# A change to a kernel

A Trainium2 kernel in raw Bass. Each change is traced through the code before it is run; then its result is given, and at the end why.

## The inputs

From the reference program:

~~~python
D_MODEL = 1024
BATCH = 1
SEQ = 512
DEPTH = 2
N_MIXERS = 2
N_META = 16
N_HEADS = 8
HEAD_DIM = D_MODEL // (2 * N_HEADS)
V_DIM = 2 * HEAD_DIM
CONV_WIDTH = 3
CONV_GROUPS = 8
D_FF = 4 * D_MODEL
Q_BLOCK = 128
RMS_EPS = 1e-6
N_ATTN_LAYERS = (DEPTH + 1) // 2
N_CONV_LAYERS = DEPTH // 2
DEPTH_2 = 1
CHUNK = 64
D_MIX = D_MODEL
D_POOL = D_MIX // 2
POOL_WINDOWS = (2, 4, 8, 16)
N_POOL_GROUPS = len(POOL_WINDOWS)
POOL_GROUP = D_POOL // N_POOL_GROUPS
D_RWKV = D_MIX - D_POOL
RWKV_HEAD = 64
N_RWKV_HEADS = D_RWKV // RWKV_HEAD
DECAY_LORA = 64
AAA_LORA = 64
D_SHIFT = 3 * D_RWKV + DECAY_LORA + AAA_LORA
D_IN = 2 * D_POOL + D_SHIFT + D_RWKV
NORM_EPS = 1e-6
GN_EPS = 64e-5
_drawn_inputs = setup_inputs
def setup_inputs(seed=0):
    out = dict(first_inputs(seed))
    for name, value in second_inputs(seed + 1).items():
        if name != "x":
            out[name + "_2"] = value
    return out
def setup_inputs(seed=0):
    import zlib
    import numpy as np
    out = dict(_drawn_inputs(seed))
    spreads = {}
    factors = {'pool_scale_2': 7.931,
     'a0_2': 6.386,
     'k_k_2': 21.71,
     'k_a_2': 3.415,
     'gn_gain_2': 6.109,
     'gn_bias_2': 28.195}
    for name, (base, spread) in spreads.items():
        noise = np.random.default_rng([zlib.crc32(name.encode()), seed]).standard_normal(out[name].shape)
        drawn = base * np.exp(spread * noise) if base else spread * noise
        out[name] = __import__('jax').numpy.asarray(drawn.astype(out[name].dtype))
    for name, factor in factors.items():
        out[name] = (out[name] * factor).astype(out[name].dtype)
    return out
~~~

## The kernel

This version passes the check below. Parts that the changes do not touch are left out, as marked.

~~~python
from contextlib import ExitStack
import math
import numpy as np
import concourse.bass as bass
from concourse import mybir
F32 = mybir.dt.float32
F32R = mybir.dt.float32r
ACT = mybir.ActivationFunctionType
ALU = mybir.AluOpType
P = 128
D = 1024
KT = D // P
META, SEQ = 16, 512
# ... lines 14 to 32 left out
C_BLK = C_DIST + TOK
# ... lines 34 to 41 left out
PAIRS = 4
# ... lines 43 to 54 left out
def part(cols, half=None):
    return where(cols)[0] if half is None else [where(cols)[0][half]]
def block_part(cols, half=None):
# ... lines 58 to 60 left out
    return [[(*cols, BANK, 2 * BANK)], [(cols[0], SPLIT, BANK, mid)], [(SPLIT, cols[1], mid, 2 * BANK)]][
        0 if half is None else half + 1]
# ... lines 63 to 82 left out
def held(cols, j, half):
    w = cols[1] - cols[0]
    first = SPLIT - cols[0]
    if half is None:
# ... lines 87 to 90 left out
def program(nc, xT, vecs, consts, mats, weights, out):
    NBLK = weights.shape[0]
    with ExitStack() as whole:
# ... lines 94 to 162 left out
        BK = sb("BK", [P, PAIRS, NCH, 2, CH], F32, second)
        bonus = sb("bonus", [P, PAIRS, SEQ], F32, second)
        g_end = sb("g_end", [P, PAIRS, NCH], F32, second)
# ... lines 166 to 168 left out
        sgs, avs = (sg[:], sq[:, 1, 0:SEQ]), (av[:], sq[:, 0, 0:SEQ])
# ... lines 170 to 175 left out
        PV = whole.enter_context(nc.psum_tensor("PV", [P, BANK], F32))
# ... lines 177 to 205 left out
        def S(name):
            if name not in sems:
                sems[name] = sem(name)
            return sems[name]
        def bank(n):
            return (G[0][:, 0:BANK], G[0][:, BANK:], G[1][:, 0:BANK], G[1][:, BANK:], ST[:, 0:BANK], ST[:, BANK:],
                    PO[:], PV[:])[n]
# ... lines 213 to 271 left out
        Z_SLOT = [0] + [i + p for p in range(PAIRS) for i in (1, 5, 9)]
        def feature_step(j):
            p, i = divmod(j - 2, 5)
            return (p, i) if j >= 2 and p < PAIRS else (None, None)
        START = [("gram", 0), ("gram", 1), ("lm", 0), ("lm", 1)]
# ... lines 277 to 283 left out
        def woven():
            tails = {n + str(g): (n, g) for n, g in TAIL}
            starts = {n + str(g): (n, g) for n, g in START}
            steps = [(system_, 0, *t) for t in START]
            for p in range(PAIRS):
                for word in PERIOD:
                    if word in tails:
                        q = p - 2 if word in LATE else p - 1
                        if q >= 0:
                            steps.append((tail_, q, *tails[word]))
                    elif word in starts:
                        if p + 1 < PAIRS:
                            steps.append((system_, p + 1, *starts[word]))
                    else:
                        steps.append((system_, p, word[:-1], int(word[-1])))
                    if p == 0 and word in MIXES:
                        steps.append((mix_, MIXES[word], "mix", 0))
            other = [(tail_, PAIRS - 2, *tails[word]) for word in LATE] + [(tail_, PAIRS - 1, *t) for t in TAIL]
# ... lines 302 to 307 left out
            return steps, ends + [(out_, j, "out", 0) for j in range(n, O2_EARLY)]
        system_, tail_, mix_, out_ = range(4)
        STEPS, ENDS = woven()
# ... lines 311 to 349 left out
        def _(pool):
# ... lines 351 to 365 left out
            pool.wait_ge(S("BK_ready"), 4 * PAIRS)
# ... lines 367 to 396 left out
        def _(act):
# ... lines 398 to 432 left out
            def post_squares(b0, i, cols, layer, n):
# ... lines 434 to 442 left out
                def half_square_of(j, half):
# ... lines 444 to 449 left out
                    if before is not None:
# ... lines 451 to 573 left out
            for s in range(TURNS):
# ... lines 575 to 585 left out
                if s % 3 == 1 and turned_head(s) is not None:
# ... lines 587 to 628 left out
            for j in range(25):
# ... lines 630 to 634 left out
                if i == 0:
# ... lines 636 to 638 left out
                    nc.scalar.activation(sgs[p % 2], bank(4), ACT.Sigmoid, bias=col(V_W0, p)).then_inc(S("sg_ready"), 1)
# ... lines 640 to 647 left out
                    nc.scalar.activation(kn[:], bank(6), ACT.Sqrt).then_inc(S("kn_ready"), 1)
                    act.wait_ge(S("cp_ready"), p + 1)
                    nc.scalar.activation(Gt[:], cs[:], ACT.Exp, scale=-DECAY).then_inc(S("Gt_ready"), 1)
                    nc.scalar.activation(Gi[:], cs[:], ACT.Exp, scale=DECAY).then_inc(S("Gi_ready"), 1)
                    nc.scalar.activation(Gp[:], Gp[:], ACT.Exp, scale=-DECAY).then_inc(S("Gp_ready"), 1)
                for n in {20: range(4), 21: (4,), 22: (5,), 23: (6,), 24: (7,)}.get(j, ()):
                    act.wait_ge(tile_out, B_IN2 + 18 + n)
                    nc.scalar.activation(gate[:, n], gate[:, n], ACT.Silu).then_inc(S("gate_ready"), 1)
            def copy_out(need, n, done, dst, src):
                act.wait_ge(S(need), n)
                nc.scalar.activation(dst, src, ACT.Copy).then_inc(S(done), 1)
            def system(p, name, g):
                n2 = 2 * p + g + 1
                if name == "turn":
                    act.wait_ge(S("rv_turned"), p + 1)
                    for x in range(2):
                        nc.scalar.activation(UV[p % 2][x][ROW[1 - x]], chunks(bank(0))[ROW[1 - x]], ACT.Copy)\
                            .then_inc(S("vt_out"), 1)
                    copy_out("at_turned", p + 1, "at_out", at_, chunks(bank(1)))
                elif name == "D2":
                    copy_out("d2_ready", n2, "d2_out", PB2[:, g].rearrange("p k c t -> p (k c t)"), bank(2 + g))
                elif name == "bk":
                    for x in range(2):
                        copy_out("bk_turned", p + 1, "bk_out", BKt[p % 2][x][:], chunks(bank(x)))
                elif name == "D4":
                    copy_out("d4_ready", n2, "d4_out", PB4[:, g].rearrange("p k c t -> p (k c t)"), bank(2 + g))
                elif name == "D8":
                    copy_out("d8_ready", n2, "d8_out", B8[:, HALF[g]], chunks(bank(2 + g)[:, 0:4 * CH]))
                elif name == "td":
                    copy_out("td_ready", n2, "td_out", PB2[:, g, 0], chunks(bank(4 + g)[:, 0:4 * CH]))
                    if g == 1:
                        copy_out("w_ready", p + 1, "w_out", Wm, chunks(bank(0)))
                elif name == "ht":
                    copy_out("ht_ready", n2, "ht_out", B8[:, HALF[g]], chunks(bank(4 + g)[:, 0:4 * CH]))
                elif name == "q":
                    copy_out("q_ready", p + 1, "q_out", BK[:, p, :, 0, :], chunks(bank(4)))
                elif name == "pt":
                    copy_out("pt_ready", p + 1, "pt_out", BK[:, p, :, 1, :], chunks(bank(5)))
            def tail(p, name, c):
                if name == "y":
                    copy_out("y_ready", p + 1, "yt_out", gn_y, bank(7))
                elif name == "sq":
                    act.wait_ge(S("yc_ready"), p + 1)
                    nc.scalar.activation(gn_sd, gn_c, ACT.Square).then_inc(S("ysq_ready"), 1)
                elif name == "sd":
                    act.wait_ge(S("var_ready"), p + 1)
                    nc.scalar.activation(gn_sd, bank(7), ACT.Sqrt, scale=1.0 / HD, bias=eps_t[:, 1:2])\
                        .then_inc(S("sd_ready"), 1)
            def last_high(k):
                if k < 4:
                    act.wait_ge(S("ya_ready"), k + 1)
                else:
                    act.wait_ge(S("yb_ready"), k - 3)
                src = zu[:, k, PAD:] if k < 4 else z[:, 1 + k, 1:]
# ... lines 702 to 712 stand in the diff
                        b = B_O2 + n // KT + 4
                        split(b, b % 4)
            last_high(KT - 1)
            for j in range(KT):
                act.wait_ge(tile_out, B_O2 + j + 1)
                if j >= 2:
                    act.wait_ge(psq_added, POST_ADD * 4 + j - 1)
                nc.scalar.activation(sq[:, j % 2, 0:SEQ], hres[:, j, META:], ACT.Square).then_inc(psq_ready, 1)
                if j - 1 in BESIDE:
                    nc.scalar.activation(hres[:, j - 1, META:], hres[:, j - 1, META:], ACT.Copy, scale=col(V_FG, j - 1))\
                        .then_inc(S("rstd_copied"), 1)
            act.wait_ge(post_sum, 9)
            nc.scalar.activation(rms[:, 0:4], G[0][:, 0:4], ACT.Sqrt, scale=1.0 / D, bias=eps_t[:, 0:1]).then_inc(rms_ready, 1)
            act.wait_ge(S("rstd_spread"), 2)
            nc.scalar.activation(t1[:, 0, 0:SEQ], G[1][:, 0:BANK], ACT.Copy).then_inc(S("rstd_copied"), 1)
        @block.vector
        def _(dve):
            def stat_recip(s, cols, half=None):
                c = tokens(cols, half)
                dve.wait_ge(rms_ready, stat_count(s, half))
                nc.vector.reciprocal(rstd[:, s % 2, c], rms[:, c]).then_inc(rstd_ready, 1)
            def low_x(f, layer, n, k, cols, half=None):
                c = tokens(cols, half)
                dve.wait_ge(x_hi, x_base(f) + KT * (half or 0) + k + 1)
                hi, lo = (x2h, x2l) if layer == 2 else (xh, xl)
                o = tokens(cols, half, META) if layer == 2 else c
                nc.vector.scalar_tensor_tensor(lo[:, k, o], hres[:, k, c], gain(layer, n, k), hi[:, k, o].bitcast(F32),
                                               ALU.mult, ALU.subtract).then_inc(x_ready, 1)
            def add_square(i, j, cols, half=None):
                c = tokens(cols, half, cols[0])
                dve.wait_ge(psq_ready, POST_SQ * i + half_square(j, half))
                if j == 0:
                    nc.vector.tensor_copy(acc[:, c], sq[:, 0, c]).then_inc(psq_added, 1)
                else:
                    dve.wait_ge(psq_added, POST_ADD * i + half_added(j, half) - 1)
                    nc.vector.tensor_tensor(acc[:, c], acc[:, c], sq[:, j % 2, c], ALU.add).then_inc(psq_added, 1)
            def tile_to_m(j, acc_of, c, pos, before, count):
                mt = tile(m, j, c)
                if before is None:
                    nc.vector.tensor_copy(mt, acc_of[:, pos]).then_inc(count, 1)
                else:
                    dve.wait_ge(tile_out, j + (before + 1))
                    nc.vector.tensor_tensor(mt, acc_of[:, pos], mt, ALU.add).then_inc(count, 1)
            def out_tiles(b0, cols, before):
                def body(b, j, s):
                    dve.wait_ge(block_done, b + 1)
                    tile_to_m(j, G[s % 2], slice(0, cols[1] - cols[0]), block_slice(cols), before, tile_out)
                blocks(dve, b0, 8, body)
            def low_w(b):
                dve.wait_ge(hi_ready, b + 1)
                nc.vector.tensor_tensor(wlo[:, b % 4], raw[:, b % 2], whi[:, b % 4].bitcast(F32), ALU.subtract)\
                    .then_inc(lo_ready, 1)
            def last_tiles(i, b0, cols, before, norm, pre):
                s = 2 * i + 1
# ... lines 767 to 925 left out
            for s in range(TURNS):
# ... lines 927 to 932 left out
                if s % 3 == 1 and turned_head(s) is not None:
# ... lines 934 to 972 left out
                    last = nc.vector.scalar_tensor_tensor(conv_tiles(j)[r][:, o], ps, 1.0,
                                                          rstd[:, 0, NEED[0] + o.start:NEED[0] + o.stop],
                                                          ALU.mult, ALU.mult)
                last.then_inc(tile_out, 1)
            for n in range(HELD):
                conv_tile(n)
            for j in range(KT):
                for n in range(max(HELD, 3 * j), 3 * j + 3):
                    conv_tile(n)
                own, gate_in, gated = conv_tiles(j)
                dve.wait_ge(tile_out, B_CI + 3 * j + 3)
                taps = [vec[:, V_CONV + CW * j + i:V_CONV + CW * j + i + 1] for i in range(CW)]
                nc.vector.tensor_tensor(gated, gated, gate_in, ALU.mult).then_inc(conv_step, 1)
                dve.wait_ge(conv_step, 5 * j + 1)
                y = m[:, j, 2:2 + SEQ]
                nc.vector.tensor_scalar(y, gated[:, 0:SEQ], taps[0], None, ALU.mult).then_inc(conv_step, 1)
                dve.wait_ge(conv_step, 5 * j + 2)
                for i in (1, 2):
                    nc.vector.scalar_tensor_tensor(y, gated[:, i:i + SEQ], taps[i], y, ALU.mult, ALU.add)\
                        .then_inc(conv_step, 1)
                    dve.wait_ge(conv_step, 5 * j + 2 + i)
                nc.vector.tensor_tensor(y, y, own[:, 2:2 + SEQ], ALU.mult).then_inc(conv_step, 1)
                dve.wait_ge(conv_step, 5 * j + 5)
                dve.wait_ge(a_hi, 40 + j + 1)
                nc.vector.tensor_tensor(al[1][:, j, 0:SEQ], y, ah[1][:, j, 0:SEQ].bitcast(F32), ALU.subtract)\
                    .then_inc(a_ready, 1)
            last_tiles(2, B_CO, OUT, None, (1, 1), (1, 2))
            mlp(1, OUT, 6)
            last_tiles(3, B_MLP[1] + DOWN[3], OUT, B_MLP[1] + DOWN[2], (1, 3), (2, 0))
            dve.wait_ge(con2_loaded, 16)
            nc.vector.memset(z[:, :, 0:1], 0.0).then_inc(S("pads_set"), 1)
            nc.vector.memset(zu[:, :, 0:PAD], 0.0).then_inc(S("pads_set"), 1)
            nc.vector.memset(t1[:, :, 0:PAD], 0.0).then_inc(S("pads_set"), 1)
            dve.wait_ge(S("pads_set"), 3)
            def input_tile(j):
                b = B_IN2 + j
                dst = z[:, Z_SLOT[j], 1:] if j < 13 else zu[:, j - 13, PAD:] if j < 17 else gate[:, j - 17]
                dve.wait_ge(block_done, b + 1)
                for ps, _ in held_tile(j, b, OUT):
                    nc.vector.scalar_tensor_tensor(dst, ps, 1.0, rstd[:, 0, META:], ALU.mult, ALU.mult).then_inc(tile_out, 1)
            for j in range(HELD):
                input_tile(j)
            for j in range(25):
                b = B_IN2 + j
                if j >= HELD:
                    input_tile(j)
                if 1 <= j <= 13:
                    i = j - 1
                    zi = z[:, Z_SLOT[i]]
                    dve.wait_ge(tile_out, b)
                    if i >= 2:
                        dve.wait_ge(S("shifted"), i - 1)
                    nc.vector.tensor_tensor(t1[:, i % 2, PAD:], zi[:, 0:SEQ], zi[:, 1:], ALU.subtract)\
                        .then_inc(S("shift_step"), 1)
                    dve.wait_ge(S("shift_step"), i + 1)
# ... lines 1028 to 1035 stand in the diff
                    continue
                zk, zr = z[:, 1 + p, 1:], z[:, 5 + p, 1:]
                if i == 1:
                    dve.wait_ge(S("sg_ready"), p + 1)
                    nc.vector.tensor_tensor_scan(cs[:], con[:, C_RESET:C_RESET + SEQ], sgs[p % 2], 0.0, ALU.mult, ALU.add)\
                        .then_inc(S("cs_ready"), 1)
                    dve.wait_ge(S("cs_ready"), p + 1)
                    nc.vector.tensor_tensor(Gp[:], cs[:], sgs[p % 2], ALU.subtract).then_inc(S("cp_ready"), 1)
                    dve.wait_ge(S("av_ready"), p + 1)
                    dve.wait_ge(S("cp_ready"), p + 1)
                    nc.vector.tensor_scalar(sgs[p % 2], avs[p % 2], 1.0, col(V_KA, p), ALU.subtract, ALU.mult)\
                        .then_inc(S("ka_ready"), 1)
                    dve.wait_ge(S("ka_ready"), p + 1)
                    dve.wait_ge(S("shifted"), 3 * p + 2)
                    nc.vector.scalar_tensor_tensor(k2[:], sgs[p % 2], 1.0, zk, ALU.add, ALU.mult).then_inc(S("k2_ready"), 1)
                elif i == 2:
                    dve.wait_ge(S("kn_ready"), p + 1)
                    nc.vector.tensor_scalar(kn[:], kn[:], 1e-12, None, ALU.max).then_inc(S("km_ready"), 1)
                    dve.wait_ge(S("km_ready"), p + 1)
                    nc.vector.reciprocal(kn[:], kn[:]).then_inc(S("kr_ready"), 1)
                elif i == 3:
                    dve.wait_ge(S("Gp_ready"), p + 1)
                    dve.wait_ge(S("k2_ready"), p + 1)
                    dve.wait_ge(S("shifted"), 3 * p + 3)
                    nc.vector.scalar_tensor_tensor(sgs[p % 2], zr, col(V_RK, p), k2[:], ALU.mult, ALU.mult)\
                        .then_inc(S("rk_ready"), 1)
                    dve.wait_ge(S("kr_ready"), p + 1)
                    nc.vector.scalar_tensor_tensor(cs[:], zk, col(V_KK, p), kn[:], ALU.mult, ALU.mult)\
                        .then_inc(S("kk_ready"), 1)
                    nc.vector.tensor_tensor(zr, zr, Gt[:], ALU.mult).then_inc(S("R_ready"), 1)
                    dve.wait_ge(S("kk_ready"), p + 1)
                    nc.vector.scalar_tensor_tensor(zk, cs[:], -1.0, Gp[:], ALU.mult, ALU.mult).then_inc(S("al_ready"), 1)
                    nc.vector.tensor_tensor(avs[p % 2], cs[:], avs[p % 2], ALU.mult).then_inc(S("bb_ready"), 1)
                elif i == 4:
                    nc.vector.tensor_copy(g_end[:, p], chunks(Gt[:])[:, :, CH - 1]).then_inc(S("end_ready"), 1)
                    dve.wait_ge(S("bb_ready"), p + 1)
                    dve.wait_ge(S("R_ready"), p + 1)
                    dve.wait_ge(S("al_ready"), p + 1)
                    for x in range(2):
                        r = ROW[x]
                        nc.vector.tensor_tensor(BK[r, p, :, x, :], chunks(avs[p % 2][r]), chunks(Gi[r]), ALU.mult)\
                            .then_inc(S("BK_ready"), 1)
                        nc.vector.tensor_tensor(BK[r, p, :, 1 - x, :], chunks(k2[r]), chunks(Gi[r]), ALU.mult)\
                            .then_inc(S("BK_ready"), 1)
            def mask(c0):
                return con[:, c0:c0 + CH].unsqueeze(1).to_broadcast([P, 4, CH])
            def system(p, name, k):
                n2 = 2 * p + k + 1
                def add_out(need, dst, base, based, done):
                    dve.wait_ge(S(need), n2)
                    dve.wait_ge(S(based), n2)
                    nc.vector.tensor_tensor(dst, chunks(bank(4 + k)[:, 0:4 * CH]), base[:, HALF[k]], ALU.add)\
                        .then_inc(S(done), 1)
                if name == "gram":
                    dve.wait_ge(S("gram_ready"), n2)
# ... lines 1091 to 1118 left out
                elif name == "z2":
                    add_out("z2_ready", Zb[:, HALF[k]], Yb, "y4_out", "z2_out")
                elif name == "z3":
                    add_out("z3_ready", Ya[:, HALF[k]], Yb, "y4_out", "z3_out")
            def tail(p, name, c):
                U = UV[p % 2]
                if name == "u":
                    if c == 0:
                        dve.wait_ge(S("q_out"), p + 1)
                        for x in range(2):
                            nc.vector.tensor_copy(U[x][ROW[x], 0, :], BK[ROW[x], p, 0, 0, :]).then_inc(S("u_out"), 1)
                        return
                    if c < NCH - 1:
                        dve.wait_ge(S("s_out"), (NCH - 1) * p + c)
                        nc.vector.tensor_scalar(Sg[:], state(p, c), g_end[:, p, c:c + 1], None, ALU.mult)\
                            .then_inc(S("sg_out"), 1)
                    dve.wait_ge(S("u_ready"), (NCH - 1) * p + c)
                    for x in range(2):
                        nc.vector.tensor_tensor(U[x][ROW[x], c, :], bank(6)[ROW[x], 0:CH], BK[ROW[x], p, c, 0, :], ALU.add)\
                            .then_inc(S("u_out"), 1)
                elif name == "s":
                    end = g_end[:, p, c:c + 1]
                    dve.wait_ge(S("s_ready"), (NCH - 1) * p + c + 1)
                    if c == 0:
                        nc.vector.tensor_scalar(state(p, 1), bank(6)[:, CH:2 * CH], end, None, ALU.mult)\
                            .then_inc(S("s_out"), 1)
                    else:
                        dve.wait_ge(S("sg_out"), (NCH - 2) * p + c)
                        nc.vector.scalar_tensor_tensor(state(p, c + 1), bank(6)[:, CH:2 * CH], end, Sg[:], ALU.mult, ALU.add)\
                            .then_inc(S("s_out"), 1)
                elif name == "mu":
                    dve.wait_ge(S("yt_out"), p + 1)
                    dve.wait_ge(S("mu_ready"), p + 1)
                    nc.vector.scalar_tensor_tensor(gn_c, bank(7), -1.0 / HD, gn_y, ALU.mult, ALU.add)\
                        .then_inc(S("yc_ready"), 1)
                elif name == "norm":
                    if c < 4:
                        if c == 0:
                            dve.wait_ge(S("sd_ready"), p + 1)
                        q = slice(P * c, P * c + P)
                        nc.vector.reciprocal(gn_y[:, q], gn_sd[:, q]).then_inc(S("rs_ready"), 1)
                    elif c == 4:
                        dve.wait_ge(S("rs_ready"), 4 * (p + 1))
                        nc.vector.scalar_tensor_tensor(gn_c, gn_c, col(V_GG, p), gn_y, ALU.mult, ALU.mult)\
                            .then_inc(S("yn_ready"), 1)
                    elif c == 5:
                        dve.wait_ge(S("yn_ready"), p + 1)
                        nc.vector.scalar_tensor_tensor(gn_c, gn_c, col(V_GB, p), bonus[:, p], ALU.add, ALU.add)\
                            .then_inc(S("yw_ready"), 1)
                    else:
                        dve.wait_ge(S("yw_ready"), p + 1)
                        dve.wait_ge(S("gate_ready"), 5 + p)
                        nc.vector.tensor_tensor(z[:, 5 + p, 1:], gn_c, gate[:, 4 + p], ALU.mult).then_inc(S("yb_ready"), 1)
            def last_low(k):
                src = zu[:, k, PAD:] if k < 4 else z[:, 1 + k, 1:]
                dve.wait_ge(x_hi, x_base(5) + k + 1)
# ... lines 1175 to 1186 stand in the diff
                        if n + 2 < KT - 1:
                            last_low(n + 2)
                    else:
                        dve.wait_ge(S("mix_ready"), n + 1)
                        dve.wait_ge(S("gate_ready"), n + 1)
                        nc.vector.scalar_tensor_tensor(zu[:, n, PAD:], bank(6 + n % 2), col(V_POOL, n), gate[:, n], ALU.mult,
                                                       ALU.mult).then_inc(S("ya_ready"), 1)
            last_low(KT - 1)
            for j in range(KT):
                if j < OPEN:
                    dve.wait_ge(S("sum_ready"), j + 1)
                else:
                    dve.wait_ge(block_done, B_O2 + j + 1)
                nc.vector.tensor_tensor(hres[:, j, META:], bank(j), hres[:, j, META:], ALU.add).then_inc(tile_out, 1)
                if j >= 1:
                    add_square(4, j - 1, OUT)
            dve.wait_ge(rms_ready, stat_count(9))
            nc.vector.reciprocal(rstd[:, 1, 0:4], rms[:, 0:4]).then_inc(rstd_ready, 1)
            dve.wait_ge(S("rstd_spread"), 1)
            for k in ALONE:
                nc.vector.scalar_tensor_tensor(hres[:, k, META:], hres[:, k, META:], col(V_FG, k), G[0][:, BANK:], ALU.mult,
                                               ALU.mult).then_inc(S("out_ready"), 1)
        @block.tensor
        def _(pe):
            def first_sums(g):
                pe.wait_ge(sq_ready, 2 * g + 2)
                pe.wait_ge(odd_ready, 2 * g + 2)
                for t0, t1_, p0, p1 in part(ALL):
                    for r in range(4):
                        last = nc.tensor.matmul(ST[32 * r:32 * r + 32, p0:p1], ones[:, 0:32], first_square(4 * g + r)[:, t0:t1_],
                                                start=g == 0, stop=g == 1, skip_group_check=True)
                last.then_inc(sq_used, 4)
            def four_sums(s, g, cols, half):
                if g == 0:
                    pe.wait_ge(rms_ready, stat_count(s - 1, half))
                (_, _, p0, p1), = part(cols, half)
                pe.wait_ge(sq_ready, sq_base(s) - KT // 2 + KT * half + 4 * g + 4)
                for r in range(4):
                    k = 4 * g + r
                    last = nc.tensor.matmul(ST[32 * r:32 * r + 32, p0:p1], ones[:, 0:32], squared_row(k, cols, half),
                                            start=g == 0, stop=g == 1, skip_group_check=True)
                last.then_inc(sq_used, 4)
            def joined(s, cols, half):
                (_, _, p0, p1), = part(cols, half)
                pe.wait_ge(sums_out, s + half)
                nc.tensor.matmul(ST[:, p0:p1], ones, t1[:, half, 0:p1 - p0], start=True, stop=True).then_inc(sum_joined, 1)
            def post_stat(s, cols, half=None):
                off = cols[0]
                i = (s - 1) // 2
                pe.wait_ge(rms_ready, stat_count(s - 1, 1 if half is None else half))
                pe.wait_ge(psq_added, POST_ADD * i + half_added(KT - 2, half))
                for t0, t1_, p0, p1 in part(cols, half):
                    nc.tensor.matmul(ST[:, p0:p1], ones, acc[:, t0 - off:t1_ - off], start=True, stop=False,
                                     skip_group_check=True)
                pe.wait_ge(psq_ready, POST_SQ * i + half_square(KT - 1, half))
# ... lines 1242 to 1261 left out
            def first_blocks(i, b0, hi, lo, cols):
                s = 2 * i + 2
                off = META if hi is x2h else 0
# ... lines 1265 to 1332 left out
            def product(b0, n, ready, first, hi, lo, cols, off, start=None, end=None, skip=0):
                def body(b, j, s, lead=False):
                    begin(b, start is not None and isinstance(j, int) and j == HELD)
                    for k in range(KT):
                        if lead:
                            pe.wait_ge(ready, first + k + 1)
                        some(G[s % 2], s, [k], hi, lo, META if hi is x2h else off, block_part(cols))
# ... lines 1340 to 1343 left out
                if start is not None:
# ... lines 1345 to 1349 left out
                if start is not None and n > 8:
# ... lines 1351 to 1358 left out
                for j in range(done, n if end is None else n - HELD):
                    body(b0 + j, j, (b0 + j) % 4)
                if end is not None:
# ... lines 1362 to 1475 left out
            for s in range(2, TURNS):
# ... lines 1477 to 1506 left out
                    turn_weights(prev[1])
                    quarter(s, 3)
                    values(prev[1])
                else:
                    if turned_head(s) is not None:
                        turn_head(turned_head(s), s)
                    quarter(s, 0)
                    quarter(s, 1)
                    for n in cur:
                        scores(n)
                    for t in prev[:1]:
                        turn_weights(t)
                    quarter(s, 2)
                    if prev:
                        values(prev[0])
                        turn_weights(prev[1])
                    quarter(s, 3)
                    if prev:
                        values(prev[1])
            product(B_AO, 8, a_ready, 0, ah[0], al[0], NEED, NEED[0], end=0, skip=2)
            def mlp(layer, cols, i):
                b0 = B_MLP[layer]
                for c in range(FF_CHUNKS + 1):
                    f = 5 * layer + c + 1
                    if c < FF_CHUNKS:
                        product(b0 + UP[c], 8, x_ready, 0, xh, xl, cols, 0, start=None if c else i)
                    if c >= 1:
                        product(b0 + DOWN[c - 1], 8, a_ready, 8 * (f - 1), ah[(f - 1) % 2], al[(f - 1) % 2], cols,
                                cols[0], end=i + 1 if c == FF_CHUNKS else None)
            mlp(0, NEED, 0)
            product(B_CI, 24, x_ready, 0, xh, xl, NEED, 0, start=1)
            for ks in (range(KT - 1), [KT - 1]):
                for j in range(2):
                    if ks[0] == 0:
                        begin(B_CO + j)
                    for k in ks:
                        pe.wait_ge(a_ready, 40 + k + 1)
                        some(G[j], j, [k], ah[1], al[1], OUT[0], block_part(OUT))
                    if ks[0]:
                        last_of[0].then_inc(block_done, 1)
            product(B_CO, 8, a_ready, 40, ah[1], al[1], OUT, OUT[0], end=2, skip=2)
            mlp(1, OUT, 2)
            blk = con[:, C_BLK:C_BLK + P]
            pe.wait_ge(con2_loaded, 16)
            pe.wait_ge(mat_loaded, 16)
            def mm(out_, lhsT, rhs, start=True, stop=True):
                return nc.tensor.matmul(out_, lhsT, rhs, start=start, stop=stop)
            for j in range(25):
                if j == 0:
                    first_blocks(3, B_IN2, x2h, x2l, OUT)
                elif j in (2, 3) or j >= 6:
                    ahead = j + 2 if j < 4 else j
                    pe.wait_ge(lo_ready, B_IN2 + ahead + 1)
                    pe.wait_ge(tile_out, B_IN2 + ahead - 3)
# ... lines 1561 to 1572 stand in the diff
                        pe.wait_ge(S("tanh_ready"), 1)
                        pe.wait_ge(rms_ready, stat_count(8, 1))
                    else:
                        pe.wait_ge(S("av_ready"), p)
                    mm(bank(4), mat[0:HD, ps], tw[:]).then_inc(S("ww_ready"), 1)
                    mm(bank(5), mat[HD:P, ps], z[HD:P, 0, 1:]).then_inc(S("aa_ready"), 1)
                elif i == 1:
                    pe.wait_ge(S("ksq_ready"), p + 1)
# ... lines 1581 to 1586 stand in the diff
                        last = mm(out_(x, c), lhsT(x, c), rhs(x, c))
                return last
            def eye(x, c):
                return con[ROW[x], C_IDENT + HD * x:C_IDENT + HD * x + HD]
            def at4(b):
                return lambda x, c: bank(b + c // 4)[ROW[x], CH * (c % 4):CH * (c % 4) + CH]
            def at8(b, swap=False):
                return lambda x, c: bank(b)[ROW[1 - x if swap else x], CH * c:CH * c + CH]
            def of(t):
                return lambda x, c: t[ROW[x], c, :]
            def kind_of(t, kind):
                return lambda x, c: t[ROW[x], c // 4, kind, c % 4, :]
            def system(p, name, g):
                n2 = 2 * p + g + 1
                DT = lambda x, c: DL[x][ROW[x], c, :]
                LakT = lambda x, c: DL[x][ROW[1 - x], c, :]
                al = lambda x, c: alpha(p, x, c)
                halves = range(2)
                if name == "gram":
                    if p == 0 and g == 0:
                        pe.wait_ge(S("BK_ready"), 4 * PAIRS)
                        pe.wait_ge(tile_out, B_IN2 + 25)
                    elif p:
                        pe.wait_ge(S(("w_out", "bk_out")[g]), (1 + g) * p)
                    for c in range(4 * g, 4 * g + 4):
                        for x in range(2):
                            last = mm(bank(2 * (1 - x) + g)[:, 2 * CH * (c % 4):2 * CH * (c % 4 + 1)]
                                      .rearrange("p (k t) -> p k t", t=CH), BK[ROW[x], p, c].rearrange("p k t -> p (k t)"),
                                      z[ROW[x], 1 + p:6 + p:4, 1 + CH * c:1 + CH * c + CH])
                    last.then_inc(S("gram_ready"), 1)
                elif name == "lm":
                    if p:
                        pe.wait_ge(S(("q_out", "pt_out")[g]), p)
                    both(at4(4), al, lambda x, c: BK[ROW[x], p, c, x, :], g).then_inc(S("lm_ready"), 1)
                elif name == "turn":
                    pe.wait_ge(S("gram_out"), 12 * p + 12)
                    pe.wait_ge(S("bonus_ready"), PAIRS)
                    for c in range(NCH):
                        for x in range(2):
                            v = mm(at8(0, True)(x, c), z[ROW[x], 9 + p, 1 + CH * c:1 + CH * c + CH], eye(x, c))
                        for x in range(2):
                            a = mm(at8(1)(x, c), al(x, c), eye(x, c))
                    v.then_inc(S("rv_turned"), 1)
                    a.then_inc(S("at_turned"), 1)
                elif name == "D2":
                    if p == 0 and g == 0:
                        keep_busy(bank(7), 7)
                    pe.wait_ge(S("gram_out"), 12 * p + 6 * (g + 1))
                    pe.wait_ge(S("D_out"), n2)
                    both(lambda x, c: bank(2 + g)[ROW[x], CH * (c % 4):CH * (c % 4) + CH], DT, of(Dm), g)
                    both(lambda x, c: bank(2 + g)[ROW[x], CH * (4 + c % 4):CH * (5 + c % 4)], of(Dm), DT, g)\
                        .then_inc(S("d2_ready"), 1)
                elif name == "bk":
                    pe.wait_ge(S("vt_out"), 2 * (p + 1))
                    pe.wait_ge(S("at_out"), p + 1)
                    for c in range(NCH):
                        for x in range(2):
                            last = nc.tensor.transpose(bank(x)[:, CH * c:CH * c + CH],
                                                       BK[ROW[x], p, c].rearrange("p k t -> p (k t)"), eye(x, c))
                    last.then_inc(S("bk_turned"), 1)
                elif name == "D4":
                    pe.wait_ge(S("d2_out"), n2)
                    both(lambda x, c: bank(2 + g)[ROW[x], CH * (c % 4):CH * (c % 4) + CH], kind_of(PB2, 1), kind_of(PB2, 0), g)
                    both(lambda x, c: bank(2 + g)[ROW[x], CH * (4 + c % 4):CH * (5 + c % 4)], kind_of(PB2, 0),
                         kind_of(PB2, 1), g).then_inc(S("d4_ready"), 1)
                elif name == "y2":
                    pe.wait_ge(S("y1_out"), 2 * (p + 1))
                    both(at4(4), kind_of(PB2, 0), of(Ya), g).then_inc(S("y2_ready"), 1)
                elif name == "D8":
                    pe.wait_ge(S("d4_out"), n2)
                    both(at4(2), kind_of(PB4, 1), kind_of(PB4, 0), g).then_inc(S("d8_ready"), 1)
                elif name == "y3":
                    pe.wait_ge(S("d4_out"), n2)
                    pe.wait_ge(S("y2_out"), n2)
                    both(at4(4), kind_of(PB4, 0), of(Yb), g).then_inc(S("y3_ready"), 1)
                elif name == "y4":
                    pe.wait_ge(S("y3_out"), n2)
                    pe.wait_ge(S("d8_out"), n2)
                    both(at4(4), of(B8), of(Ya), g).then_inc(S("y4_ready"), 1)
                elif name == "td":
                    pe.wait_ge(S("bk_out"), 2 * p + 1)
                    pe.wait_ge(S("y4_out"), n2)
                    for c in range(4 * g, 4 * g + 4):
                        for x in range(2):
                            t = mm(at4(4)(x, c), of(Yb)(x, c), eye(x, c))
                        for x in range(2):
                            w = mm(at8(0)(x, c), LakT(x, c), UV[p % 2][x][ROW[1 - x], c, :])
                    t.then_inc(S("td_ready"), 1)
                    if g == 1:
                        w.then_inc(S("w_ready"), 1)
                elif name == "ht":
                    pe.wait_ge(S("td_out"), n2)
                    both(at4(4), of(ET), kind_of(PB2, 0), g).then_inc(S("ht_ready"), 1)
                elif name in ("z1", "z2", "z3"):
                    need, src = {"z1": ("ht_out", Yb), "z2": ("z1_out", Ya), "z3": ("z2_out", Zb)}[name]
                    pe.wait_ge(S(need), n2)
                    both(at4(4), of(B8), of(src), g).then_inc(S(name + "_ready"), 1)
                elif name == "q":
                    pe.wait_ge(S("z3_out"), 2 * p + 2)
                    pe.wait_ge(S("w_out"), p + 1)
                    for h in halves:
                        last = both(at8(4), of(Ya), of(Wm), h)
                    last.then_inc(S("q_ready"), 1)
# ... lines 1690 to 1694 left out
            def from_state(p, c):
                for x in range(2):
                    mm(at8(7)(x, c), state(p, c)[ROW[x]], rcv(p, x, c), stop=False)
            def from_chunk(p, c):
                for x in range(2):
                    last = mm(at8(7)(x, c), UV[p % 2][x][:, c, :], MR[p % 2][x][:, c, :], start=c == 0)
                return last
            def tail(p, name, c):
                U = UV[p % 2]
                if name == "u" and c:
# ... lines 1705 to 1707 left out
                    for x in range(2):
                        last = mm(bank(6)[ROW[x], 0:CH], BK[ROW[x], p, c, 1, :], state(p, c)[ROW[x]])
                    last.then_inc(S("u_ready"), 1)
                    from_state(p, c)
                elif name == "s":
# ... lines 1713 to 1715 left out
                    for x in range(2):
                        last = mm(bank(6)[ROW[x], CH:2 * CH], BKt[p % 2][x][:, c, :], U[x][:, c, :])
# ... lines 1718 to 1727 left out
                elif name == "mu":
                    pe.wait_ge(S("yt_out"), p + 1)
                    mm(bank(7), blk, gn_y).then_inc(S("mu_ready"), 1)
                elif name == "var":
                    pe.wait_ge(S("ysq_ready"), p + 1)
                    mm(bank(7), blk, gn_sd).then_inc(S("var_ready"), 1)
            def last_tile(i):
# ... lines 1735 to 1741 left out
                if (o, k) == (0, 0):
                    pe.wait_ge(S("q_out"), PAIRS)
                    pe.wait_ge(S("pt_out"), PAIRS)
                if (o, k) == (OPEN, 0):
                    pe.wait_ge(S("sd_ready"), PAIRS)
                w, ws = (B_O2 + i // KT) % 4, slice(P * (i % KT), P * (i % KT) + P)
                for q, (wt, xt) in enumerate(((whi, x2h), (whi, x2l), (wlo, x2h))):
                    last = mm(bank(o), wt[:, w, ws], xt[:, k, :], k == 0 and q == 0, k == KT - 1 and q == 2)
# ... lines 1750 to 1753 left out
            for steps in (STEPS, ENDS):
                for kind, n, name, g in steps:
# ... lines 1756 to 1761 left out
                    else:
# ... lines 1763 to 1765 left out
                        mm(bank(6 + n % 2), mat[:, SEQ + P * n:SEQ + P * n + P], (Gt, Gi, cs, Gp)[n][:])\
# ... lines 1767 to 1770 left out
            for t in range(4):
                mm(G[0][:, t:t + 1], acc[:, P * t:P * t + P], ones[:, 0:1], t == 0, False)
            pe.wait_ge(psq_ready, POST_SQ * 4 + half_square(KT - 1, None))
            for t in range(4):
                last = mm(G[0][:, t:t + 1], sq[:, 1, P * t:P * t + P], ones[:, 0:1], False, t == 3)
            last.then_inc(post_sum, 1)
            pe.wait_ge(rstd_ready, stat_count(9))
            for b in (1, 2):
                for t in range(4):
                    last = mm(bank(b)[:, P * t:P * t + P], rstd[:, 1, t:t + 1].to_broadcast([P, P]), ident)
# ... lines 1781 to 1786 left out
def kernel(**inputs):
# ... lines 1788 to 1825 left out
    w += [w2[[20, *(i + p for p in range(PAIRS) for i in (12, 8, 16)), *range(0, 8), *range(21, 25)]]]
# ... lines 1827 to 1839 left out
~~~

## The check

Each version is built for the chip and then run in the instruction-level simulator with its race detector on. The run must end, and the outputs must be finite and agree with the reference within bounds. A version can fail by a data race, a semaphore race, a deadlock, NaN or inf, wrong values, a read of memory that it has not written, or a refusal by the build. The simulator fills memory that was never written with NaN and refuses most reads of bytes that still belong to an earlier tile.

## Change 1, to the kernel above

~~~diff
--- before.py
+++ after.py
@@ -702,11 +702,14 @@
                 nc.scalar.activation(x2h[:, k, :], src, ACT.Copy).then_inc(x_hi, 1)
             for steps in (STEPS, ENDS):
                 if steps is ENDS:
-                    for k in range(KT - 1):
+                    for k in range(4, KT - 1):
                         last_high(k)
                 for kind, n, name, g in steps:
                     if kind == system_:
                         system(n, name, g)
+                        if n == PAIRS - 1 and name == "z2":
+                            last_high(2 * g)
+                            last_high(2 * g + 1)
                     elif kind == tail_:
                         tail(n, name, g)
                     elif kind == out_ and n % KT == KT - 1:
@@ -1028,8 +1031,8 @@
                     nc.vector.scalar_tensor_tensor(zi[:, 1:], t1[:, i % 2, PAD:], col(V_MU, Z_SLOT[i]), zi[:, 1:], ALU.mult,
                                                    ALU.add).then_inc(S("shifted"), 1)
                 p, i = feature_step(j)
-                if i == 0 and p or j == 2 + 5 * PAIRS:
-                    q = (j - 2) // 5 - 1
+                if i == 2 and p or j == 4 + 5 * PAIRS:
+                    q = (j - 4) // 5 - 1
                     dve.wait_ge(S("bonus_sum"), q + 1)
                     nc.vector.tensor_tensor(bonus[:, q], bank(7), z[:, 9 + q, 1:], ALU.mult).then_inc(S("bonus_ready"), 1)
                 if i is None:
@@ -1175,12 +1178,11 @@
                 nc.vector.tensor_tensor(x2l[:, k, :], src, x2h[:, k, :].bitcast(F32), ALU.subtract)\
                     .then_inc(x_ready, 1)
             for steps in (STEPS, ENDS):
-                if steps is ENDS:
-                    last_low(0)
-                    last_low(1)
                 for kind, n, name, g in steps:
                     if kind == system_:
                         system(n, name, g)
+                        if n == PAIRS - 1 and name == "z3":
+                            last_low(g)
                     elif kind == tail_:
                         tail(n, name, g)
                     elif kind == out_:
@@ -1561,12 +1563,6 @@
                     some(bank(ahead % 4), ahead % 4, range(KT), x2h, x2l, META, [(*OUT, 0, SEQ)])
                     last_of[0].then_inc(block_done, 1)
                 p, i = feature_step(j)
-                if i == 0 and p or j == 2 + 5 * PAIRS:
-                    q = (j - 2) // 5 - 1
-                    pe.wait_ge(S("rk_ready"), q + 1)
-                    if q:
-                        pe.wait_ge(S("bonus_ready"), q)
-                    mm(bank(7), blk, sgs[q % 2]).then_inc(S("bonus_sum"), 1)
                 if i == 0:
                     ps = slice(P * p, P * p + P)
                     if p == 0:
@@ -1581,6 +1577,12 @@
                     if p:
                         pe.wait_ge(S("kn_ready"), p)
                     mm(bank(6), blk, kn[:]).then_inc(S("knorm_sum"), 1)
+                if i == 1 and p or j == 3 + 5 * PAIRS:
+                    q = (j - 3) // 5 - 1
+                    pe.wait_ge(S("rk_ready"), q + 1)
+                    if q:
+                        pe.wait_ge(S("bonus_ready"), q)
+                    mm(bank(7), blk, sgs[q % 2]).then_inc(S("bonus_sum"), 1)
             def both(out_, lhsT, rhs, g):
                 for c in range(4 * g, 4 * g + 4):
                     for x in range(2):
~~~

### Trace

1. The diff, in order.
 - ACT: `last_high(0..3)` moves from the head of ENDS to pair 3's `z2` steps, two per g. It touches x2h, zu, ya_ready and x_hi.
 - DVE: the bonus product moves from i == 0 (or j == 22) to i == 2 (or j == 24). It touches bank 7, z[9+q], bonus, bonus_sum and bonus_ready.
 - DVE: `last_low(0)` and `last_low(1)` move to pair 3's `z3` steps g = 0 and 1. They touch x2l, x_hi and x_ready.
 - PE: the bonus sum leaves i == 0 (or j == 22).
 - PE: it returns after the knorm matmul at i == 1 (or j == 23). It touches bank 7, blk, sgs and rk_ready.

2. Are the calls to `last_high` complete and in order? `z2` with g = 0 gives k = 0, 1, and g = 1 gives k = 2, 3. ENDS gives `range(4, 7)`, then `last_high(KT - 1)` gives 7. That is eight increments of x_hi in k order, provided `z20` precedes `z21`. Each k below 4 still follows its own wait, `ya_ready` at k + 1. ACT has no `z2` branch in `system`, so the call does nothing before the new lines.

3. Can ACT stall there for ever? ya_ready is raised by DVE in mix steps, which `woven` adds only when `p == 0`. These need mix_ready and gate_ready; ACT raises gate_ready to 8 inside its 25-trip loop. By pair 3 the four mixes precede on the DVE queue. ACT therefore needs nothing from a later pair-3 step.

4. Can DVE stall at `z3`? `last_low(0)` waits x_hi at base + 1, and `last_low(1)` at base + 2. Both come from ACT's `z2`, g = 0, after earlier ACT copies such as `ht`. Those copies need PE work preceding z3. DVE has finished the z3 additions before each wait, so no cycle appears.

5. Does an old reader of x2h remain? The last feature blocks read x2h and x2l on PE. ACT waits `tile_out` at B_IN2 + 25 for gate n = 7, and DVE raises that count after block_done of j = 24. The DVE reader in `low_x` precedes block production through x_ready. For x2l, DVE itself waited for that last block_done. The new writes therefore follow those readers. Whether x2h or x2l shares bytes with system buffers stands in omitted allocation lines and is not guessed.

6. Does the source change under `last_low`? DVE writes zu[n] at mix n, ACT waits for ya_ready, and DVE then waits for x_hi. This chain also covers DVE's own write completion. ENDS continues with `last_low(n + 2)`, beginning with 2, so x_ready keeps order 0, 1, 2.

7. Indices of the bonus sum. PE with p = 1, i = 1 has j = 8 and q = 5 // 5 - 1 = 0. At p = 2, j = 13 and q = 1; at p = 3, j = 18 and q = 2. At j = 23, q = 20 // 5 - 1 = 3. DVE has j = 9, 14, 19, 24 with the same q. `range(25)` includes 24, so bonus_ready reaches PAIRS. The DVE block stands before `if i is None: continue`, so the last one is reached.

8. Does PE's wait resolve? rk of q is at DVE j = 5q + 5, before PE's j = 5q + 8 needs it. bonus_ready for q - 1 comes at DVE j = 5q + 4. Its input tile needs a block that PE has issued by then. For q = 3 these are DVE j = 20 and 19 against PE j = 23. There is no circular need.

9. Can sgs be overwritten before the later matmul reads it? sgs[q % 2] is rewritten by ACT for pair q + 2 after ww_ready q + 3. That matmul is issued at PE j = 5q + 12, after the bonus at 5q + 8. The Trainium skill's TensorE page says matmuls start and complete in program order, so the read is finished. Pair q + 1 writes the other parity. For q = 2 and 3 no later feature pair writes sgs.

10. The knorm matmul uses bank 6 and the bonus sum bank 7; feature sums use 4 and 5, and ahead blocks use 0 to 3. DVE reads bank 7 after bonus_sum, while PE's next bonus write waits bonus_ready. Each bonus product has one PSUM input, bank 7, and z in SBUF. During the loop no bank conflict appears.

11. What follows the final bonus read? At j = 24 DVE first runs `input_tile(24)`, raising tile_out to B_IN2 + 25, and then reads bank 7. Earlier that read was at j = 22, before the count. PE's first gram waits only BK_ready and that tile_out. Gram writes banks 0 to 3 and lm banks 4 and 5, so neither meets bank 7.

12. Does `keep_busy(bank(7), 7)` in D2 of pair 0 meet the read? It stands before D2's own waits. Only `turn` carries `pe.wait_ge(S("bonus_ready"), PAIRS)`. If turn precedes D2, all four bonus reads are done. If D2 came first, bank 7 would be written beside a DVE read, which the PSUM page counts as a collision. PERIOD is omitted. The printed branches on both PE and ACT run turn, D2, bk, D4, consistent with turn first, but the order is not proved.

13. Mixes write banks 6 and 7 only after some pair-0 word; their waits are omitted. State work on bank 7 belongs to tails, which start after pair 0's turn and thus after bonus_ready 4. `turn` also reads z[9+p], unchanged by the bonus.

14. Weighing. The index shifts, counts, sgs reuse and the early x2h writes close. The riskiest access is DVE's last read of bank 7 at j = 24 against PE's keep_busy, closed by the bonus_ready wait in `turn` if that step comes first. A data race is the residual risk, along with hidden aliasing. The forecast leans to a pass.

Verdict before the run: it passes the check (chance of passing: 63 in 100).

### Result

The version failed with a data race.

~~~text
PsumBankConflict: PSUM bank conflict (core 0): PE WRITE(PV) and the earlier DVE READ(PV) both use PSUM bank 7, partitions 0-31, and nothing orders them: the earlier instruction is DVE instruction #1078 and engine PE is only synchronized with DVE instructions through #1077.
Prior Instruction I-5813 : DVE TensorTensor wait:S[bonus_sum]>=4 out=[dt.float32@bonus_set+1536:[[2048, 128], [1, 512]]] in=[dt.float32@PV_set:[[512, 128], [1, 512]], dt.float32@z_set+6157:[[6669, 128], [1, 512]]] op=AluOpType.mult  update:S[bonus_ready]++1
Current Instruction I-15956 :  PE Matmult out=[dt.float32@PV_set:[[512, 128], [1, 128]]] in=[dt.float32@con_set+128:[[1808, 128], [1, 128]], dt.float32@con_set:[[1808, 128], [1, 128]]] start_tensor_calc=True stop_tensor_calc=True tile_size=(128, 128) tile_position=(0, 0) 
~~~

## Trying a fix

Step 12 found it. PE's I-15956 is likely `keep_busy(bank(7), 7)`; DVE #1078, I-5813, is the j = 24 product, after #1077, likely `input_tile(24)`. PE needs `bonus_ready` at `PAIRS` first; placed in the first `gram`, it also covers the bank 7 mixes.

~~~diff
--- before.py
+++ after.py
@@ -1609,4 +1609,5 @@
                         pe.wait_ge(S("BK_ready"), 4 * PAIRS)
                         pe.wait_ge(tile_out, B_IN2 + 25)
+                        pe.wait_ge(S("bonus_ready"), PAIRS)
                     elif p:
                         pe.wait_ge(S(("w_out", "bk_out")[g]), (1 + g) * p)
~~~

The first `gram` precedes every other system step, so `keep_busy` and all mixes now follow the fourth bonus read. No deadlock is added: `bonus_ready` 4 needs only `bonus_sum` 4, issued by PE at j = 23, and the tile of j = 24, already awaited. The semaphore's count is unchanged. What remains is a second fault hidden so far, such as shared bytes under the early x2h and x2l writes; a pass is likelier. Chance of passing: 77 in 100.

The patched version failed with a data race.

~~~text
RaceCondition: Single-core race (core 0)
WRITE(Ya) without proper synchronization with prior op WRITE(x2h) which is Activation instruction #962, but this WRITE is only synchronized with Activation instructions through #957.
Prior Instruction I-2943 : ACT Activation wait:S[ya_ready]>=4 out=[dt.float32r@x2h_set+1536:[[4096, 128], [1, 512]]] in=[dt.float32@zu_set+1600:[[2112, 128], [1, 512]], 0, 1, 0] func=ActivationFunctionType.Copy  update:S[x_hi]++1
Current Instruction I-6238 : DVE TensorTensor wait:S[y4_out]>=7 out=[dt.float32@Ya_set:[[512, 128], [1, 256]]] in=[dt.float32@ST_set:[[1024, 128], [1, 256]], dt.float32@Yb_set:[[512, 128], [1, 256]]] op=AluOpType.add  update:S[z1_out]++1
~~~

### A second try, on top of the first

The bank 7 report is gone; this race, moved in by the change, now shows. The message makes x2h's k = 3 write (offset 1536, `ya_ready` 4), ACT #962, overlap `Ya`. DVE's write with `y4_out` 7 and `z1_out` is pair 3's z1, g = 0, ordered only through ACT #957, likely the first `ht` copy. ACT has no `z2` branch, so the `last_high` lines there wait for no z matmul: ACT goes on to k = 3 straight from its last copy. z1 and z3 write `Ya` and q reads it, so the write must follow q. The left-out allocation may also put `Wm` or `Zb` under k = 0 to 2 or x2l. ACT's `pt` copy waits for PE's `pt_ready`, likely after q; all four calls fit behind it. `last_low` at z3 would then deadlock, so it moves to `pt` too.

~~~diff
--- before.py
+++ after.py
@@ -708,7 +708,7 @@
                     if kind == system_:
                         system(n, name, g)
-                        if n == PAIRS - 1 and name == "z2":
-                            last_high(2 * g)
-                            last_high(2 * g + 1)
+                        if n == PAIRS - 1 and name == "pt":
+                            for k in range(4):
+                                last_high(k)
                     elif kind == tail_:
                         tail(n, name, g)
@@ -1182,6 +1182,7 @@
                     if kind == system_:
                         system(n, name, g)
-                        if n == PAIRS - 1 and name == "z3":
-                            last_low(g)
+                        if n == PAIRS - 1 and name == "pt":
+                            last_low(0)
+                            last_low(1)
                     elif kind == tail_:
                         tail(n, name, g)
~~~

Behind `pt_ready` 4 every z and q matmul of pair 3 is likely complete, so no write or read of `Ya` follows the x2h writes. `last_low` waits for `x_hi`, which carries that order to x2l. Counts stay eight each, in k order, and no step before `pt` needs them. The risk is pair 2's tail steps placed after `pt`, should their buffers share bytes with x2h or x2l; pair 3's tails already ran beside these writes, which favours a pass. Chance of passing: 77 in 100.

The patched version passed the check.

The pass confirms that the two patches together leave no fault that the check finds; the patched version was not run on a chip. They cure both faults and add more order than needed. That ACT's `pt` copy of pair 3 comes after `q` rests on left-out lines, PERIOD and PE's `pt` branch; the pass fits it but does not show it. The first `gram` now waits for the last bonus product, where a wait before `keep_busy` would do for that call. The run's report named k = 3; moving k = 0 to 2 and `last_low` was a precaution over left-out lines, and gives up their overlap with z2 and z3.

## Why change 1 failed

The deciding rule is in the Trainium skill's PSUM page: two engines on one bank and quadrant need an order. It says that a chip raises `PSUM_COLLISION` and that colliding reads mostly return wrong data. A chip would be harmed when the accesses overlap; not run. Before the change the last product stood at j = 22, ahead of the later `tile_out` increments, so PE's wait for that count covered it.

The second rule is that an engine's write into shared SBUF bytes has to follow every access of those bytes through the earlier buffer, by a wait or an explicit drain, or by queue order behind one. A branch name orders nothing on a queue that has no instruction in that branch. Before the change the first seven `last_high` calls stood at the head of ENDS, behind ACT's last q and `pt` copies.

The trace in hindsight. Step 12 found the pair and said that the order was not proved, but it leaned the wrong way: "The printed branches on both PE and ACT run turn, D2, bk, D4, consistent with turn first". The order of `elif` branches says nothing about the order of steps, which comes from PERIOD.

The printed waits point the other way. `turn` waits `gram_out` at 12 * p + 12 and D2 waits 12 * p + 6 * (g + 1), so after `turn` the `gram_out` wait of D2 would be redundant for either g. That is strong evidence, short of proof, that D2 comes before `turn`, and so before its `bonus_ready` wait.

Step 11 correctly saw that the read now follows the count, yet it tested only gram and lm against bank 7. Step 13 is right about the tails, but the `bonus_ready` wait in `turn` does not help a write issued before it. Step 14 let that wait close the access "if that step comes first", and leaned to a pass on this unproved order.

Step 2 noted that ACT has no `z2` branch, and used it only to say that nothing runs before the new lines. It also means that nothing holds them back until z2. Step 5 left shared bytes open, and step 14 still counted "the early x2h writes" as closed.

To carry over. When a PSUM read moves behind a semaphore increment that used to cover it, list every later access of that bank by another engine, reads and filler matmuls included, and find the wait before each one. Take the order of steps from the schedule, never from the order of `elif` branches; a wait that would be redundant in one order is evidence against that order, not proof. When a write moves earlier under a step's name, check which waits its own queue has passed by then and whether they cover every earlier access of the bytes, and treat unseen buffer sharing as open.
